# A change to a kernel

A Trainium2 kernel in raw Bass for eight cores. Each change is traced through the code before it is run; then its result is given, and at the end why.

## The inputs

From the reference program:

~~~python
D_MODEL = 1024
BATCH = 1
SEQ = 512
DEPTH = 2
DEC_BATCH = 8
DEC_SEQ = 4
PAST_LEN = 4096
PAGE_SIZE = 128
N_EVEN = (DEPTH + 1) // 2
N_ODD = DEPTH // 2
D_A = D_MODEL // 2
CONV_W = 31
D_B = D_MODEL // 2
POOL_WINDOWS = (2, 4, 8, 16)
N_POOL_GROUPS = len(POOL_WINDOWS)
POOL_G = D_B // N_POOL_GROUPS
MAX_WIN = max(POOL_WINDOWS)
D_C = D_MODEL
H_C = 8
DH_C = D_C // H_C
CHUNK = 128
D_FF = 4 * D_MODEL
N_MOD = 6
EPS = 1e-6
kernel_name = "hybrid_conv_pool_gmlp_decoder_step"
_drawn_inputs = setup_inputs
def setup_inputs(seed: int = 0) -> dict:
    key = jax.random.key(seed)
    ks = iter(jax.random.split(key, 40))
    f32 = jnp.float32
    nrm = lambda shape, s: jax.random.normal(next(ks), shape, f32) * s
    gain = lambda shape: 1.0 + nrm(shape, 0.1)
    return {
        "x_prompt": nrm((BATCH, SEQ, D_MODEL), 1.0),
        "x_sample": nrm((DEC_BATCH, DEC_SEQ, D_MODEL), 1.0),
        "c_prompt": nrm((BATCH, D_MODEL), 1.0),
        "c_sample": nrm((DEC_BATCH, D_MODEL), 1.0),
        "state_conv": nrm((N_EVEN, DEC_BATCH, CONV_W - 1, D_A), 0.5),
        "state_pool": nrm((N_EVEN, DEC_BATCH, MAX_WIN - 1, D_B), 1.0),
        "w_ada": nrm((DEPTH, D_MODEL, N_MOD * D_MODEL), 0.5 * D_MODEL ** -0.5),
        "b_ada": nrm((DEPTH, N_MOD * D_MODEL), 0.1),
        "g_mix": gain((DEPTH, D_MODEL)),
        "g_ffn": gain((DEPTH, D_MODEL)),
        "w_in_ab": nrm((N_EVEN, D_MODEL, 2 * D_A + D_B), D_MODEL ** -0.5),
        "w_dw": nrm((N_EVEN, CONV_W, D_A), CONV_W ** -0.5),
        "b_dw": nrm((N_EVEN, D_A), 0.02),
        "g_conv_ln": gain((N_EVEN, D_A)),
        "b_conv_ln": nrm((N_EVEN, D_A), 0.02),
        "w_pool": nrm((N_EVEN, N_POOL_GROUPS, POOL_G, POOL_G), POOL_G ** -0.5),
        "s_pool": gain((N_EVEN, D_B)),
        "w_out_ab": nrm((N_EVEN, D_A + D_B, D_MODEL), (D_A + D_B) ** -0.5),
        "w_in_c": nrm((N_ODD, D_MODEL, 2 * D_C), D_MODEL ** -0.5),
        "g_v_ln": gain((N_ODD, D_C)),
        "b_v_ln": nrm((N_ODD, D_C), 0.02),
        "w_spatial": nrm((N_ODD, H_C, CHUNK, CHUNK), CHUNK ** -0.5),
        "b_spatial": gain((N_ODD, H_C, CHUNK)),
        "w_out_c": nrm((N_ODD, D_C, D_MODEL), D_C ** -0.5),
        "w_ffn1": nrm((DEPTH, D_MODEL, D_FF), D_MODEL ** -0.5),
        "w_ffn2": nrm((DEPTH, D_FF, D_MODEL), D_FF ** -0.5),
        "g_final": gain((D_MODEL,)),
    }
def setup_inputs(seed=0):
    import zlib
    import numpy as np
    out = dict(_drawn_inputs(seed))
    spreads = {}
    factors = {'b_dw': 8.0, 'g_conv_ln': 3.177, 'b_conv_ln': 23.103, 'b_v_ln': 2.96, 's_pool': 2.822}
    for name, (base, spread) in spreads.items():
        noise = np.random.default_rng([zlib.crc32(name.encode()), seed]).standard_normal(out[name].shape)
        drawn = base * np.exp(spread * noise) if base else spread * noise
        out[name] = __import__('jax').numpy.asarray(drawn.astype(out[name].dtype))
    for name, factor in factors.items():
        out[name] = (out[name] * factor).astype(out[name].dtype)
    return out
~~~

## The kernel

This version passes the check below. Parts that the changes do not touch are left out, as marked.

~~~python
from contextlib import ExitStack
import numpy as np
import concourse.bass as bass
from concourse import mybir
ALU = mybir.AluOpType
ACT = mybir.ActivationFunctionType
F32 = mybir.dt.float32
F32R = mybir.dt.float32r
CORES = 8
P = 128
D = 1024
KT = D // P
# ... lines 13 to 17 left out
DA = D // 2
AT = DA // P
TAPS = 31
HIST = TAPS - 1
PHIST = 15
WINDOWS = (2, 4, 8, 16)
REACH = max(WINDOWS)
FF = 4 * D
QUARTERS = FF // D
HEADS = 8
EPS = 1e-6
NMOD = 6
SH1, SC1, GT1, SH2, SC2, GT2 = range(NMOD)
KINDS = {SH1: 0, SC1: 1, SH2: 2, SC2: 3}
HALO = 32
# ... lines 33 to 35 left out
USED = SECOND + SEQ_S
GROUPS = 4
GW = D // GROUPS
BANK = 512
# ... lines 40 to 44 left out
DVE_TILES = AT - 2
POOL_TILE, ACT_TILE = AT - 2, AT - 1
POOL_DIAGS, ACT_DIAGS = 2 * D // P, 8
CONV_STEPS = DVE_TILES * TAPS + 1
OUT_AB_ORDER = (2, 3, 0, 1)
# ... lines 50 to 52 left out
V_WDW = V_BDW + AT
V_GCLN = V_WDW + TAPS * AT
V_BCLN, V_SPOOL = V_GCLN + AT, V_GCLN + 2 * AT
V_ALL = V_SPOOL + AT
C_IDENT, C_SEL = 0, P
C_BAND = 2 * P
C_BAND_HALO = C_BAND + AT * P
C_MASK, C_MASK_HALO = C_BAND_HALO + AT * REACH, C_BAND_HALO + AT * REACH + 1
C_BS = C_MASK_HALO + 1
C_ALL = C_BS + HEADS
# ... lines 63 to 67 left out
        instruction.then_inc(self.sem, 1)
        self.n += 1
    def after(self):
        self.eng.wait_ge(self.sem, self.n)
def transposed_behind(order):
    return {order.index(("ffn2", layer, q, 0)) - 2: q for layer in (order[0][1],) for q in range(QUARTERS)}
def ffn_order(layer):
    steps = [("ffn1", 0), ("ffn1", 1), ("ffn2", 0), ("ffn1", 2), ("ffn2", 1), ("ffn1", 3), ("ffn2", 2), ("ffn2", 3)]
    return [(name, layer, q, c) for name, q in steps for c in range(4)]
def stream_order():
    def ada(layer, *kinds):
# ... lines 79 to 87 stand in the diff
BLOCK_OF = {name: n for n, name in enumerate(ORDER)}
SPLITS = [n for n, name in enumerate(ORDER) if name[0] != "ada"]
SPLIT_OF = {ORDER[n]: s for s, n in enumerate(SPLITS)}
BY_BANK = (("out_ab", OUT_AB_ORDER[-1]), ("out_c", 3), *[("ffn2", layer, QUARTERS - 1, 3) for layer in range(2)])
def psum_uses():
# ... lines 93 to 102 stand in the diff
        return [f(0), f(1), *t(0), (("ffn", layer), "Y"), f(2), *t(1), f(3), *t(2), *t(3)]
    uses += ffn(0)
    uses += [("g_v", "F1"), (("ada", 1, SC1), "F0"), ("b_v", "F1"), (("xt", N_ODD, 0), "T0"), (("xt", N_ODD, 1), "T1"),
             ("g_final", "Y"), (("ada", 1, GT1), "F1"),
             ("in_v", "F0"), ("in_u", "F1"), ("spatial", "F0"), (("gate", 1, GT1), "Y"), (("ada", 1, SH2), "F1"),
             (("yt", 0), "T0"), (("yt", 1), "T1"), ("out_c", "Y"),
             (("ada", 1, SC2), "F0"), (("xt", N_FFN1, 0), "T0"), (("xt", N_FFN1, 1), "T1"),
             (("ada", 1, GT2), "F1"), (("gate", 1, GT2), "Y")]
    uses += ffn(1)
    count, of = {}, {}
    for name, region in uses:
        of[name] = (region, count.get(region, 0))
# ... lines 115 to 117 left out
def last_block(name):
    if name == "out_ab":
        return BLOCK_OF[(name, OUT_AB_ORDER[-1])]
    if name in ("in_ab", "in_v", "in_u", "out_c"):
        return BLOCK_OF[(name, 3)]
    if name == "in_ab_halo":
        return BLOCK_OF[("in_ab", 3)]
    if name == "in_pool":
        return BLOCK_OF[("in_pool", 1)]
# ... lines 127 to 133 left out
def full_counts():
    count, of = {}, {}
    for name, (region, _) in USE_OF.items():
# ... lines 137 to 141 left out
PIECES = [(N_X, 0), (N_X, 1), ("mix", "pooled"), ("mix", "convolved"), (N_FFN0, 0), (N_FFN0, 1),
# ... lines 143 to 153 left out
def decoder_step(nc, I, O):
    ctx = ExitStack()
    with ctx:
        def sb(name, shape, dt=F32, where=ctx):
            return where.enter_context(nc.sbuf_tensor(name, shape, dt))
        def sem(name):
            return ctx.enter_context(nc.semaphore(name))
        raw = sb("raw", [P, RING, BLOCK])
# ... lines 162 to 166 left out
        h_hi = sb("h_hi", [P, KT, P], F32R)
        h_lo = sb("h_lo", [P, KT, P], F32R)
# ... lines 169 to 174 left out
        slot = sb("slot", [P, C_ALL])
# ... lines 176 to 184 left out
        with ExitStack() as zone:
            x_halo = sb("x_halo", [HALO, D], where=zone)
            h_halo = sb("h_halo", [P, KT, HALO], where=zone)
            hist = sb("hist", [P, D], where=zone)
            hist_halo = sb("hist_halo", [P, 2, P], where=zone)
# ... lines 190 to 202 left out
        conv_n = acc.rearrange("p j c -> p (j c)")
# ... lines 204 to 228 left out
        sig_ready, tok_ready, a_ready, conv_step = sem("sig_ready"), sem("tok_ready"), sem("a_ready"), sem("conv_step")
# ... lines 230 to 236 left out
        def at(name):
            return region[USE_OF[name][0]]
        def full(eng, name):
            n = last_block(name)
            if n is None:
                eng.wait_ge(psum_full[USE_OF[name][0]], FULL_OF[name])
            else:
                eng.wait_ge(block_used, n + 1)
# ... lines 245 to 248 left out
        def freed(name):
            return psum_free[USE_OF[name][0]]
# ... lines 251 to 254 left out
        def _(sp):
# ... lines 256 to 271 left out
            sp.dma_start(slot[:, C_IDENT:C_IDENT + P], I["slot"][:, C_IDENT:C_IDENT + P]).then_inc(ident_loaded, 16)
# ... lines 273 to 275 left out
            sp.dma_start(slot[:, C_SEL:], I["slot"][:, C_SEL:]).then_inc(slot_loaded, 16)
            sp.wait_ge(zeroed, 2)
            sp.dma_start(hist[0:USED, :], I["hist"]).then_inc(hist_loaded, 16)
            sp.dma_start(hist_halo[:, :, :], I["hist_halo"]).then_inc(hist_loaded, 16)
# ... lines 280 to 286 left out
            for b in range(2):
                sp.wait_ge(out_ready[b], 1)
                cols = slice(b * BANK, (b + 1) * BANK)
                sp.dma_start(O["y"][:, cols], xn[:, cols]).then_inc(y_stored, 16)
# ... lines 291 to 294 left out
        def _(pool):
# ... lines 296 to 299 left out
            g.memset(hist[:, :], 0.0).then_inc(zeroed, 1)
# ... lines 301 to 312 left out
            pool.wait_ge(tok_ready, 4)
            g.dma_start(O["state"][0:USED, :], hist[0:USED, :]).then_inc(state_stored, 16)
            g.dma_start(O["state"][USED:USED + HIST, :], hist[P - HIST:P, :]).then_inc(state_stored, 16)
            g.dma_start(O["state_halo"], hist_halo[:, :, :]).then_inc(state_stored, 16)
# ... lines 317 to 319 left out
        def _(pe):
            def take(name):
                r_name, n = USE_OF[name]
                if n:
                    pe.wait_ge(psum_free[r_name], n)
                return region[r_name]
            def give(name, mm):
                mm.then_inc(psum_full[USE_OF[name][0]], 1)
            def piece_ready(name):
                pe.wait_ge(piece_lo, PIECE_OF[name] + 1)
            def transposes(name, src, rows_in):
                out = take(name)
                for i, ap in enumerate(src):
                    mm = nc.tensor.transpose(out[0:ap.shape[1], 0, i * rows_in:(i + 1) * rows_in], ap,
                                             ident[0:rows_in, 0:rows_in])
                give(name, mm)
# ... lines 336 to 339 left out
            def broadcast(name, i):
                out = take(name)
                for b in range(2):
                    mm = nc.tensor.matmul(out[:, b, :], ones[:, :], rows[:, i, b * BANK:(b + 1) * BANK], start=True, stop=True)
                give(name, mm)
            def ada(layer, i, lo=0, hi=4):
                out = take(("ada", layer, i)) if lo == 0 else at(("ada", layer, i))
                for c in range(lo, hi):
                    n = BLOCK_OF[("ada", layer, i, c)]
                    raw_landed(pe, n)
                    for kk in range(2):
                        k = 2 * c + kk
                        for grp in range(GROUPS):
                            src = kk * D + grp * GW
                            mm = nc.tensor.matmul(out[32 * grp:32 * grp + 32, 0, 0:GW], cT[:, k, :],
                                                  raw[:, n % RING, src:src + GW], start=(k == 0), stop=(k == KT - 1),
                                                  skip_group_check=True)
                    mm.then_inc(block_used, 1)
            def gate(layer, i, n):
                out = take(("gate", layer, i))
                pe.wait_ge(gate_rows_ready, n + 1)
                for grp in (0, 2, 1, 3):
# ... lines 362 to 364 left out
                    mm = nc.tensor.matmul(out[:, grp // 2, grp % 2 * GW:(grp % 2 + 1) * GW], slot[part, C_SEL:C_SEL + P],
                                          gate_rows[part, n % 2, :], start=True, stop=True, skip_group_check=True)
                    if grp == 2:
                        mm.then_inc(gate_half, 1)
                give(("gate", layer, i), mm)
            def product(name, out, k0, act, first, last, signal=True):
                s, by_bank = SPLIT_OF[name], name in BY_BANK
                banks = out.shape[1]
                for half in range(2):
                    parts_ready(pe, s, half)
                    n = (2 * s + half) % HALVES
                    w = (w_hi[:, n, :], w_lo[:, n, :])
                    for piece in range(2):
                        b, kk = (half, piece) if by_bank else (piece, half) if banks == 2 else (0, 2 * half + piece)
                        for i, (a, c) in enumerate(((0, 0), (0, 1), (1, 0))):
                            mm = nc.tensor.matmul(out[:, b, :], act[a][:, k0 + kk, :], w[c][:, piece * BANK:(piece + 1) * BANK],
                                                  start=(first and kk == 0 and i == 0),
                                                  stop=(last and kk == 4 // banks - 1 and i == 2), skip_group_check=True)
                    if half == 0:
                        mm.then_inc(half_used, 1)
                    elif signal:
                        mm.then_inc(block_used, 1)
            def halo_product(name, out, k0, parts, first, last):
                n = BLOCK_OF[name]
                w = raw[:, n % RING, :].rearrange("p (k v g n) -> p k g v n", v=parts, g=GROUPS, n=P)
                kts = w.shape[1]
                for kk in range(kts):
                    for grp in range(GROUPS):
                        mm = nc.tensor.matmul(out[32 * grp:32 * grp + 32, 0:parts * P], h_halo[:, k0 + kk, :], w[:, kk, grp],
                                              start=(first and kk == 0), stop=(last and kk == kts - 1), skip_group_check=True)
                mm.then_inc(block_used, 1)
# ... lines 396 to 401 left out
            def ffn(layer, norm):
                order = ffn_order(layer)
                behind = transposed_behind(order)
                outs = {}
                for n, (name, _, q, c) in enumerate(order):
                    if name == "ffn1":
                        if c == 0:
                            outs[q] = take(("f", layer, q))
                        if q == 0 and c in (0, 2):
                            piece_ready((norm, c // 2))
                        product(order[n], outs[q], 2 * c, (h_hi, h_lo), c == 0, c == 3)
                    else:
                        if q == 0 and c == 0:
                            outs["sum"] = take(("ffn", layer))
                        if c in (0, 2):
                            piece_ready(("ft", layer, q, c // 2))
                        parts = (h_hi, h_lo) if q == QUARTERS - 1 else (ft_hi, ft_lo)
                        product(order[n], outs["sum"], 2 * c, parts, q == 0 and c == 0, q == QUARTERS - 1 and c == 3)
                    if layer == 0 and n == 1:
                        ada(1, SH1, 2, 4)
                    if n in behind:
                        q = behind[n]
                        pe.wait_ge(square_ready, layer * QUARTERS + q + 1)
                        for b in range(2):
                            parts = [r[:, q % 2, k * P:(k + 1) * P] for k in range(4 * b, 4 * b + 4)]
                            transposes(("ft", layer, q, b), parts, P)
            pe.wait_ge(c_silu, 1)
            ada(0, SH1)
            pe.wait_ge(ident_loaded, 16)
            norm_transposes(N_X, xn)
            ada(0, SC1, 0, 2)
            pe.wait_ge(xn_ready, XN_OF[N_HALO] + 1)
            transposes("halo_t", [x_halo[:, k * P:(k + 1) * P] for k in range(KT)], HALO)
            ada(0, SC1, 2, 4)
            out, out_halo = take("in_ab"), take("in_ab_halo")
            for c in range(4):
                if c in (0, 2):
                    piece_ready((N_X, c // 2))
                product(("in_ab", c), out, 2 * c, (h_hi, h_lo), c == 0, c == 3, signal=False)
                if c == 0:
# ... lines 442 to 464 stand in the diff
                    first = HALO - HIST + tap
                    for bank, tile, matrix, n, ready, used in (
                            (0, POOL_TILE, pool_diag, POOL_DIAGS, pool_diag_ready, pool_diag_used),
                            (1, ACT_TILE, diag, ACT_DIAGS, diag_ready, diag_used)):
                        pe.wait_ge(ready, tap + 1)
                        mm = nc.tensor.matmul(conv[:, bank, 0:P], matrix[:, tap % n, :], a_ext[:, tile, first:first + P],
                                              start=(tap == 0), stop=(tap == TAPS - 1), skip_group_check=True)
                        if tap < TAPS - 1:
                            mm.then_inc(used, 1)
# ... lines 474 to 480 stand in the diff
            for i in range(AT):
# ... lines 482 to 507 stand in the diff
            mixer_product(3)
            ada(0, GT2)
            ada(1, SH1, 0, 2)
            norm_transposes(N_FFN0, xn)
            gate(0, GT2, 1)
            ffn(0, N_FFN0)
            pe.wait_ge(const_ready, 3)
            pe.wait_ge(rows_loaded, 16)
            broadcast("g_v", 0)
            ada(1, SC1, 0, 3)
            broadcast("b_v", 1)
            ada(1, SC1, 3, 4)
            norm_transposes(N_ODD, xn)
            broadcast("g_final", 2)
            ada(1, GT1, 0, 2)
            piece_ready((N_ODD, 1))
            projection("in_v", (h_hi, h_lo), lambda: ada(1, GT1, 2, 4))
            projection("in_u", (h_hi, h_lo))
            out = take("spatial")
            pe.wait_ge(ws_masked, 1)
            pe.wait_ge(v_ready, 1)
            for i in range(HEADS):
                mm = nc.tensor.matmul(out[:, i // 4, i % 4 * P:(i % 4 + 1) * P], ws_t[:, i, :], v[:, i * P:(i + 1) * P],
                                      start=True, stop=True, skip_group_check=True)
            give("spatial", mm)
            gate(1, GT1, 2)
            ada(1, SH2, 0, 3)
# ... lines 535 to 537 left out
            ada(1, SH2, 3, 4)
            piece_ready(("yt", 1))
            projection("out_c", (h_hi, h_lo))
            ada(1, SC2)
            ada(1, GT2, 0, 1)
            norm_transposes(N_FFN1, xn)
            ada(1, GT2, 1, 4)
            gate(1, GT2, 3)
            ffn(1, N_FFN1)
        @block.scalar
        def _(act):
            own = Own(act, act_step)
            sc = nc.scalar
            def half_hi(name, half):
                n, s = BLOCK_OF[name], SPLIT_OF[name]
                if s >= 2 and half == 0:
                    act.wait_ge(half_used, s - 1)
                elif s >= 2:
                    act.wait_ge(block_used, SPLITS[s - 2] + 1)
                raw_landed(act, n)
                sc.activation(w_hi[:, (2 * s + half) % HALVES, :], raw[:, n % RING, half * D:(half + 1) * D], ACT.Copy)\
                  .then_inc(hi_ready, 1)
            def weights_hi(name):
                for half in range(2):
                    half_hi(name, half)
            def four_hi(name, lo=0, hi=4):
                for c in range(lo, hi):
                    weights_hi((name, c))
# ... lines 566 to 579 left out
            def made_hi(dst, src, name):
                if name in MADE_OF:
                    act.wait_ge(piece_made, MADE_OF[name] + 1)
                sc.activation(dst, src, ACT.Copy).then_inc(piece_hi, 1)
            def norm_pieces_hi(layer, norm, sh, sc_):
# ... lines 585 to 593 left out
                act.sem_inc(freed(name), 1)
# ... lines 595 to 601 left out
            def copy_out(dst, name, signal=None):
                full(act, name)
                sc.activation(dst, wide(at(name)), ACT.Copy).then_inc(freed(name), 1)
            def ffn_hi(layer, lo, hi):
                for name in ffn_order(layer)[lo:hi]:
                    weights_hi(name)
            def diagonals(lo, hi):
                for tap in range(lo, hi):
                    if tap >= ACT_DIAGS:
                        act.wait_ge(diag_used, tap - ACT_DIAGS + 1)
                    w = V_WDW + tap * AT + ACT_TILE
                    sc.activation(diag[:, tap % ACT_DIAGS, :], ident, ACT.Copy, scale=vec[:, w:w + 1]).then_inc(diag_ready, 1)
            def ffn(layer):
                order = ffn_order(layer)
                behind = transposed_behind(order)
                for n in range(len(order)):
                    if n in behind:
                        q = behind[n]
                        psum_pieces_hi(h_hi if q == QUARTERS - 1 else ft_hi, [("ft", layer, q, b) for b in range(2)])
                    name, _, q, c = order[n]
                    if name == "ffn1" and c == 3:
                        f = ("f", layer, q)
                        full(act, f)
                        if layer or q >= 2:
                            before = (layer, q - 2) if q >= 2 else (layer - 1, q + 2)
                            act.wait_ge(psum_full["T1"], FULL_OF[("ft", *before, 1)])
                        elif q == 0:
                            act.wait_ge(state_stored, 16 * 3)
                        sc.activation(r[:, q % 2, :], wide(at(f)), ACT.Relu).then_inc(relu_ready, 1)
                        act.wait_ge(relu_ready, layer * QUARTERS + q + 1)
                        act.sem_inc(freed(f), 1)
                        sc.activation(r[:, q % 2, :], r[:, q % 2, :], ACT.Square).then_inc(square_ready, 1)
                    if n + AHEAD < len(order):
                        weights_hi(order[n + AHEAD])
            act.wait_ge(c_loaded, 16)
            sc.activation(c_sig[:, :, :], c_rows[:, :, :], ACT.Sigmoid).then_inc(c_sigmoid, 1)
            act.wait_ge(const_ready, 3)
            std(N_X)
            std(N_HALO)
            weights_hi(("in_ab", 0))
# ... lines 642 to 653 stand in the diff
            full(act, "a_halo_t")
            sc.activation(a_ext[:, :, 0:HALO], at("a_halo_t")[:, 0, 0:AT * HALO].rearrange("p (j t) -> p j t", j=AT),
                          ACT.Copy).then_inc(a_ready, 1)
# ... lines 657 to 662 stand in the diff
            act.sem_inc(freed("pool_d"), 1)
            diagonals(ACT_DIAGS, TAPS // 2)
            full(act, "pool_mix")
            for i in range(AT):
                own.step(sc.activation(h[:, AT + i, :], at("pool_mix")[:, 0, i * P:(i + 1) * P], ACT.Copy,
                                       scale=vec[:, V_SPOOL + i:V_SPOOL + i + 1]))
            own.after()
            act.sem_inc(freed("pool_mix"), 1)
# ... lines 671 to 688 stand in the diff
            added_std(0, N_FFN0)
            norm_pieces_hi(0, N_FFN0, SH2, SC2)
            ffn_hi(0, 0, 2)
            copy_out(gates[:, 1, :], ("gate", 0, GT2))
            ffn_hi(0, 2, AHEAD)
            ffn(0)
            copy_out(g_v, "g_v")
            added_std(1, N_ODD)
            copy_out(b_v, "b_v")
            norm_pieces_hi(1, N_ODD, SH1, SC1)
            copy_out(g_final, "g_final")
            four_hi("in_v")
            four_hi("in_u")
            std(N_V)
            full(act, "in_u")
            sc.activation(u[:, :], wide(at("in_u")), ACT.Copy).then_inc(u_ready, 1)
            act.wait_ge(u_ready, 1)
            act.sem_inc(freed("in_u"), 1)
            copy_out(gates[:, 0, :], ("gate", 1, GT1))
            psum_pieces_hi(h_hi, [("yt", 0), ("yt", 1)])
            four_hi("out_c")
            added_std(2, N_FFN1)
            norm_pieces_hi(1, N_FFN1, SH2, SC2)
            ffn_hi(1, 0, 1)
            copy_out(gates[:, 1, :], ("gate", 1, GT2))
# ... lines 714 to 716 left out
            for b in range(2):
                act.wait_ge(x_added, 2 * len(GATED) - 1 + b)
                cols = slice(b * BANK, (b + 1) * BANK)
                own.step(sc.activation(xn[:, cols], x[:, cols], ACT.Square, scale=D ** -0.5, accum_out=squares[b]))
# ... lines 721 to 729 left out
        def _(dve):
            own = Own(dve, dve_step)
            dv = nc.vector
            def half_lo(name, half):
                n, s = BLOCK_OF[name], SPLIT_OF[name]
                dve.wait_ge(hi_ready, 2 * s + half + 1)
                buf = (2 * s + half) % HALVES
                dv.tensor_tensor(w_lo[:, buf, :], raw[:, n % RING, half * D:(half + 1) * D],
                                 w_hi[:, buf, :].bitcast(F32), ALU.subtract).then_inc(lo_ready, 1)
            def weights_lo(name):
                for half in range(2):
                    half_lo(name, half)
            def four_lo(name, lo=0, hi=4):
                for c in range(lo, hi):
                    weights_lo((name, c))
# ... lines 745 to 752 left out
            def mean_square(norm, rows_in=P):
                joined(norm, 2, rows_in)
                mean, var, out = [stat[0:rows_in, norm, i:i + 1] for i in (12, 13, 14)]
                dv.scalar_tensor_tensor(out, mean, mean, var, ALU.mult, ALU.add).then_inc(var_ready, 1)
            def variance(norm, halves):
                moments(norm, halves)
                joined(norm, len(halves))
                dv.tensor_copy(stat[:, norm, 14:15], stat[:, norm, 13:14]).then_inc(var_ready, 1)
# ... lines 761 to 768 left out
            def normalise(norm, dst, src, rows_in=P):
                dv.tensor_scalar(dst, src, inverse_root(norm, rows_in), None, ALU.mult).then_inc(xn_ready, 1)
            def modulation(layer, i):
                name, kind = ("ada", layer, i), KINDS[i]
                full(dve, name)
                own.after()
                dv.transpose(mod_t.rearrange("p k c -> p (k c)"), at(name)[:, 0, 0:GW]).then_inc(freed(name), 1)
                dve.wait_ge(freed(name), USE_OF[name][1] + 1)
                dst = mod[:, layer, kind]
                bias = vec[:, V_BADA + (layer * len(KINDS) + kind) * KT:][:, 0:KT].unsqueeze(2).broadcast_to([P, KT, 2])
                own.step(dv.tensor_tensor(dst, mod_t[:, :, 0:2], bias, ALU.add))
                if i in (SC1, SC2):
                    gain = vec[:, (V_GMIX if i == SC1 else V_GFFN) + layer * KT:][:, 0:KT]
                    own.after()
                    own.step(dv.scalar_tensor_tensor(dst, dst, 1.0, gain.unsqueeze(2).broadcast_to([P, KT, 2]),
                                                     ALU.add, ALU.mult))
            def gate(layer, i, n):
# ... lines 786 to 790 left out
                dve.sem_inc(freed(name), 1)
            def modulated(layer, norm, sh, sc):
                own.after()
                dve.sem_inc(mod_ready, 1)
                shift, scale = mod[:, layer, KINDS[sh]], mod[:, layer, KINDS[sc]]
                for b in range(2 if norm == N_X else 1):
                    ks, name = slice(4 * b, 4 * b + 4), ("xt", norm, b)
                    full(dve, name)
                    parts = [(h[:, ks, lo:hi], at(name)[:, 0, :].rearrange("p (k t) -> p k t", t=P)[:, :, lo:hi],
# ... lines 800 to 804 left out
                    dve.sem_inc(freed(name), 1)
# ... lines 806 to 808 left out
                    dve.sem_inc(piece_made, 1)
            def piece(dst_lo, src, dst_hi, name):
                dve.wait_ge(piece_hi, PIECE_OF[name] + 1)
                return dv.tensor_tensor(dst_lo, src, dst_hi.bitcast(F32), ALU.subtract).then_inc(piece_lo, 1)
# ... lines 813 to 816 left out
            def psum_pieces_lo(lo, hi, names):
                for b, name in enumerate(names):
# ... lines 819 to 822 left out
                    dve.sem_inc(freed(name), 1)
            def add(cols):
                dv.tensor_tensor(x[:, cols], x[:, cols], xn[:, cols], ALU.add).then_inc(x_added, 1)
            def gated_add(name, n):
                gate_name = (("gate", 0, GT1), ("gate", 0, GT2), ("gate", 1, GT1), ("gate", 1, GT2))[n]
                dve.wait_ge(freed(gate_name), USE_OF[gate_name][1] + 1)
                dve.wait_ge(half_used, SPLIT_OF[ORDER[last_block(name)]] + 1)
                def product(cols):
                    out = wide(at(name))
                    own.step(dv.tensor_tensor(xn[:, cols], out[:, cols], gates[:, n % 2, cols], ALU.mult))
# ... lines 833 to 838 left out
                add(SECOND_BANK)
                dve.sem_inc(freed(name), 1)
            def ffn_lo(layer, lo, hi):
                for name in ffn_order(layer)[lo:hi]:
                    weights_lo(name)
            def ffn(layer):
                order = ffn_order(layer)
                behind = transposed_behind(order)
                for n in range(len(order)):
                    if n in behind:
                        q = behind[n]
                        lo, hi = (h_lo, h_hi) if q == QUARTERS - 1 else (ft_lo, ft_hi)
                        psum_pieces_lo(lo, hi, [("ft", layer, q, b) for b in range(2)])
                    if n + AHEAD < len(order):
                        weights_lo(order[n + AHEAD])
                    if layer == 0 and n == 0:
                        modulation(1, SH1)
            dve.wait_ge(c_sigmoid, 1)
            dve.wait_ge(const_ready, 1)
            dv.tensor_tensor(cT[:, :, 0:2], c_rows[:, :, :], c_sig[:, :, :], ALU.mult).then_inc(c_silu, 1)
# ... lines 859 to 867 left out
            modulation(0, SH1)
            modulation(0, SC1)
            modulated(0, N_X, SH1, SC1)
            piece(h_lo[:, 0:4, :], h[:, 0:4, :], h_hi[:, 0:4, :], (N_X, 0))
            weights_lo(("in_ab", 0))
            piece(h_lo[:, 4:, :], h[:, 4:, :], h_hi[:, 4:, :], (N_X, 1))
            shift, scale = [mod[:, 0, KINDS[i], :, 0:1].broadcast_to([P, KT, HALO]) for i in (SH1, SC1)]
            full(dve, "halo_t")
            dv.tensor_tensor(h_halo[:, :, :], at("halo_t")[:, 0, 0:KT * HALO].rearrange("p (k t) -> p k t", k=KT), scale,
                             ALU.mult).then_inc(freed("halo_t"), 1)
# ... lines 878 to 884 stand in the diff
                     (hist_halo[:, 0, :], hist_halo[:, 1, :], slot[:, C_MASK_HALO:C_MASK_HALO + 1], sig_halo, "in_ab_halo", P))
            for i, (past, _, mask, sigmoid, name, cols) in enumerate(parts):
                dve.wait_ge(sig_ready, i + 1)
# ... lines 888 to 898 stand in the diff
                        n = tap * DVE_TILES + j
                        src = a_ext[:, j, HALO - HIST + tap:HALO - HIST + tap + P]
                        w = vec[:, V_WDW + tap * AT + j:V_WDW + tap * AT + j + 1]
                        if tap == 0:
                            dv.tensor_scalar(acc[:, j, :], src, w, vec[:, V_BDW + j:V_BDW + j + 1], ALU.mult, ALU.add)\
                              .then_inc(conv_step, 1)
                        else:
                            dve.wait_ge(conv_step, n - DVE_TILES + 1)
# ... lines 907 to 915 stand in the diff
            bias = vec[:, V_BDW + DVE_TILES:V_BDW + AT].unsqueeze(2).broadcast_to([P, AT - DVE_TILES, P])
# ... lines 917 to 931 stand in the diff
                own.step(dv.tensor_scalar(affine[:, j, :], at("conv_n")[:, 1, j * P:(j + 1) * P], gain, bias, ALU.mult, ALU.add))
            own.after()
# ... lines 934 to 941 stand in the diff
            gated_add("out_ab", 0)
            normalise(N_FFN0, xn[:, :], x[:, :])
            gate(0, GT2, 1)
            modulated(0, N_FFN0, SH2, SC2)
            norm_pieces_lo(N_FFN0)
            ffn_lo(0, 0, AHEAD)
            ffn(0)
            gated_add(("ffn", 0), 1)
            normalise(N_ODD, xn[:, :], x[:, :])
            modulation(1, SC1)
            modulated(1, N_ODD, SH1, SC1)
            norm_pieces_lo(N_ODD)
            four_lo("in_v")
            gate(1, GT1, 2)
            four_lo("in_u")
            full(dve, "in_v")
            variance(N_V, [at("in_v")[:, b, :] for b in range(2)])
            own.step(dv.tensor_scalar(v[:, :], wide(at("in_v")), stat[:, N_V, 12:13], inverse_root(N_V),
                                      ALU.subtract, ALU.mult))
            own.after()
            dve.sem_inc(freed("in_v"), 1)
            own.step(dv.tensor_tensor(v[:, :], v[:, :], g_v, ALU.mult))
            own.after()
            dv.tensor_tensor(v[:, :], v[:, :], b_v, ALU.add).then_inc(v_ready, 1)
            full(dve, "spatial")
            dve.wait_ge(u_ready, 1)
            for i in range(HEADS):
                cols = slice(i * P, (i + 1) * P)
                own.step(dv.scalar_tensor_tensor(u[:, cols], at("spatial")[:, i // 4, i % 4 * P:(i % 4 + 1) * P],
                                                 slot[:, C_BS + i:C_BS + i + 1], u[:, cols], ALU.add, ALU.mult))
            own.after()
            dve.sem_inc(freed("spatial"), 1)
            dve.sem_inc(y_ready, 1)
            psum_pieces_lo(h_lo, h_hi, [("yt", 0), ("yt", 1)])
            four_lo("out_c")
            modulation(1, SH2)
            gated_add("out_c", 2)
            normalise(N_FFN1, xn[:, :], x[:, :])
            modulation(1, SC2)
# ... lines 981 to 988 left out
            dv.tensor_tensor(u[:, SECOND_BANK], x[:, SECOND_BANK], g_final[:, SECOND_BANK], ALU.mult).then_inc(scaled, 1)
            rstd = inverse_root(N_FINAL)
            dve.sem_inc(rstd_ready, 1)
# ... lines 992 to 999 left out
    I = {n: nc.dram_tensor(f"in_{n}", s, F32, kind="ExternalInput").ap() for n, s in ins.items()}
# ... lines 1001 to 1003 left out
def weight_block(w, name):
    kind, c = name[0], name[-1]
    if kind == "ada":
        _, layer, i, _ = name
# ... lines 1008 to 1018 left out
    elif kind == "ffn1":
        _, layer, q, _ = name
        b = w["w_ffn1"][layer][ROWS * c:ROWS * (c + 1), q * D:(q + 1) * D]
    elif kind == "ffn2":
        _, layer, q, _ = name
# ... lines 1024 to 1054 left out
def kernel(**inputs):
# ... lines 1056 to 1073 left out
    for core in ROLES:
        x, x_halo = np.zeros((P, D), f32), np.zeros((HALO, D), f32)
        hist, hist_halo = np.zeros((USED, D), f32), np.zeros((HALO, D), f32)
        slot = slot_constants(core)
# ... lines 1078 to 1097 left out
        hist_halo = np.ascontiguousarray(hist_halo.reshape(HALO, 2, GROUPS, P).transpose(2, 0, 1, 3).reshape(P, 2, P))
# ... lines 1099 to 1112 left out
        for at in (0, SECOND):
# ... lines 1114 to 1120 left out
~~~

## The check

Each version is built for the chip and then run in the instruction-level simulator with its race detector on. The run must end, and the outputs must be finite and agree with the reference within bounds. A version can fail by a data race, a semaphore race, a deadlock, NaN or inf, wrong values, a read of memory that it has not written, or a refusal by the build. The simulator fills memory that was never written with NaN and refuses most reads of bytes that still belong to an earlier tile.

## Change 1, to the kernel above

~~~diff
--- before.py
+++ after.py
@@ -79,9 +79,10 @@
         return [("ada", layer, i, c) for i in kinds for c in range(4)]
     def four(name):
         return [(name, c) for c in range(4)]
-    gate1, shift1, ffn0 = ada(1, GT1), ada(1, SH1), ffn_order(0)
-    return [*ada(0, SH1, SC1), *four("in_ab"), ("in_pool", 0), ("in_pool", 1), *ada(0, SH2, SC2, GT1),
-            *[("out_ab", c) for c in OUT_AB_ORDER], *ada(0, GT2), *shift1[:2], *ffn0[:2], *shift1[2:], *ffn0[2:],
+    gate0, gate1, shift1, ffn0 = ada(0, GT1), ada(1, GT1), ada(1, SH1), ffn_order(0)
+    out_ab = [("out_ab", c) for c in OUT_AB_ORDER]
+    return [*ada(0, SH1, SC1), *four("in_ab"), ("in_pool", 0), ("in_pool", 1), *ada(0, SH2, SC2), *gate0[:1],
+            *out_ab[:2], *gate0[1:], *out_ab[2:], *ada(0, GT2), *shift1[:2], *ffn0[:2], *shift1[2:], *ffn0[2:],
             *ada(1, SC1), *gate1[:2], *four("in_v")[:2], *gate1[2:], *four("in_v")[2:], *four("in_u"), *ada(1, SH2),
             *four("out_c"), *ada(1, SC2), *ada(1, GT2), *ffn_order(1)]
 ORDER = stream_order()
@@ -93,10 +94,10 @@
     uses = [(("ada", 0, SH1), "F1"), (("xt", N_X, 0), "T0"), (("xt", N_X, 1), "T1"), (("ada", 0, SC1), "Y"),
             ("halo_t", "F0"),
             ("in_ab", "F0"), ("in_ab_halo", "Y"), ("in_pool", "F1"),
-            ("a_t", "T1"), ("a_halo_t", "F0"), (("ada", 0, SH2), "T0"), ("pool_d", "F1"), ("conv_pe", "F0"),
-            ("pool_mix", "Y"), (("ada", 0, SC2), "T1"), (("ada", 0, GT1), "F1"), (("gate", 0, GT1), "F1"),
-            ("conv_t", "T0"), ("out_ab", "Y"),
-            ("conv_n", "F0"), (("ada", 0, GT2), "F0"), (("ada", 1, SH1), "F1"),
+            ("a_t", "T1"), ("a_halo_t", "F0"), ("conv_pe", "F0"), ("pool_d", "F1"),
+            ("pool_mix", "Y"), (("ada", 0, SH2), "T1"), ("conv_t", "T0"), (("ada", 0, SC2), "F1"),
+            ("conv_n", "F0"), (("ada", 0, GT1), "T1"), ("out_ab", "Y"), (("gate", 0, GT1), "F1"),
+            (("ada", 0, GT2), "F0"), (("ada", 1, SH1), "F1"),
             (("xt", N_FFN0, 0), "T0"), (("xt", N_FFN0, 1), "T1"), (("gate", 0, GT2), "Y")]
     def ffn(layer):
         f, t = (lambda q: (("f", layer, q), f"F{q % 2}")), (lambda q: [(("ft", layer, q, b), f"T{b}") for b in range(2)])
@@ -442,23 +443,14 @@
                     pe.wait_ge(halo_made, 1)
                 halo_product(("in_ab", c), out_halo[:, 0, :], 2 * c, 2, c == 0, c == 3)
             out = take("in_pool")
-            for c in range(2):
-                product(("in_pool", c), out[:, 0:1, :], 4 * c, (h_hi, h_lo), c == 0, c == 1, signal=False)
-                halo_product(("in_pool", c), out[:, 1, :], 4 * c, 1, c == 0, c == 1)
+            product(("in_pool", 0), out[:, 0:1, :], 0, (h_hi, h_lo), True, False, signal=False)
+            pe.wait_ge(tok_ready, 1)
+            transposes("a_t", [hist[:, j * P:(j + 1) * P] for j in range(AT)], P)
+            halo_product(("in_pool", 0), out[:, 1, :], 0, 1, True, False)
             pe.wait_ge(tok_ready, 2)
-            transposes("a_t", [hist[:, j * P:(j + 1) * P] for j in range(AT)], P)
             transposes("a_halo_t", [hist_halo[:, 0, :]], P)
-            ada(0, SH2)
-            out = take("pool_d")
-            pe.wait_ge(tok_ready, 4)
-            for i in range(AT):
-                cols = slice(DA + i * P, DA + (i + 1) * P)
-                nc.tensor.matmul(out[:, 0, i * P:(i + 1) * P], hist[:, cols], slot[:, C_BAND + i * P:C_BAND + (i + 1) * P],
-                                 start=True, stop=False, skip_group_check=True)
-                mm = nc.tensor.matmul(out[:, 0, i * P:i * P + REACH], hist_halo[:, 1, :],
-                                      slot[:, C_BAND_HALO + i * REACH:C_BAND_HALO + (i + 1) * REACH], start=False, stop=True,
-                                      skip_group_check=True)
-            give("pool_d", mm)
+            product(("in_pool", 1), out[:, 0:1, :], 4, (h_hi, h_lo), False, True, signal=False)
+            halo_product(("in_pool", 1), out[:, 1, :], 4, 1, False, True)
             conv = take("conv_pe")
             def convolve(lo, hi):
                 for tap in range(lo, hi):
@@ -474,7 +466,18 @@
                         elif bank:
                             give("conv_pe", mm)
             pe.wait_ge(a_ready, 2)
-            convolve(0, TAPS // 2)
+            convolve(0, 4)
+            out = take("pool_d")
+            pe.wait_ge(tok_ready, 4)
+            for i in range(AT):
+                cols = slice(DA + i * P, DA + (i + 1) * P)
+                nc.tensor.matmul(out[:, 0, i * P:(i + 1) * P], hist[:, cols], slot[:, C_BAND + i * P:C_BAND + (i + 1) * P],
+                                 start=True, stop=False, skip_group_check=True)
+                mm = nc.tensor.matmul(out[:, 0, i * P:i * P + REACH], hist_halo[:, 1, :],
+                                      slot[:, C_BAND_HALO + i * REACH:C_BAND_HALO + (i + 1) * REACH], start=False, stop=True,
+                                      skip_group_check=True)
+            give("pool_d", mm)
+            convolve(4, TAPS // 2)
             out = take("pool_mix")
             pe.wait_ge(pool_w_loaded, 16)
             pe.wait_ge(d_ready, 1)
@@ -482,26 +485,27 @@
                 mm = nc.tensor.matmul(out[:, 0, i * P:(i + 1) * P], w_pool[:, i, :], d[:, i, :], start=True, stop=True,
                                       skip_group_check=True)
             give("pool_mix", mm)
-            ada(0, SC2, 0, 2)
+            ada(0, SH2, 0, 2)
             convolve(TAPS // 2, TAPS)
-            ada(0, SC2, 2, 4)
+            ada(0, SH2, 2, 4)
             pe.wait_ge(conv_step, CONV_STEPS)
             transposes("conv_t", [acc[:, j, :] for j in range(AT)], P)
-            ada(0, GT1, 0, 3)
-            piece_ready(("mix", "pooled"))
-            out = take("out_ab")
-            def mixer_product(i):
-                c = OUT_AB_ORDER[i]
-                product(("out_ab", c), out, 2 * c, (h_hi, h_lo), i == 0, i == 3)
+            ada(0, SC2)
             pe.wait_ge(xn_ready, XN_OF[N_CONV] + 1)
             out_n = take("conv_n")
             for bank in range(2):
                 for j in range(AT):
                     mm = nc.tensor.transpose(out_n[:, bank, j * P:(j + 1) * P], conv_n[:, j * P:(j + 1) * P], ident)
             give("conv_n", mm)
-            ada(0, GT1, 3, 4)
+            ada(0, GT1, 0, 1)
+            piece_ready(("mix", "pooled"))
+            out = take("out_ab")
+            def mixer_product(i):
+                c = OUT_AB_ORDER[i]
+                product(("out_ab", c), out, 2 * c, (h_hi, h_lo), i == 0, i == 3)
             mixer_product(0)
             mixer_product(1)
+            ada(0, GT1, 1, 4)
             piece_ready(("mix", "convolved"))
             mixer_product(2)
             gate(0, GT1, 0)
@@ -642,12 +646,14 @@
             for b in range(2):
                 made_hi(h_hi[:, 4 * b:4 * b + 4, :], h[:, 4 * b:4 * b + 4, :], (N_X, b))
             four_hi("in_ab", 1, 4)
-            four_hi("in_pool", 0, 2)
+            weights_hi(("in_pool", 0))
+            half_hi(("in_pool", 1), 0)
             table_of(ACT.Sigmoid)
-            diagonals(0, ACT_DIAGS)
             full(act, "in_ab")
             sc.activation(sig[:, :], at("in_ab")[:, 1, :], ACT.Sigmoid).then_inc(sig_ready, 1)
             sc.activation(sig_halo[:, :], at("in_ab_halo")[:, 0, P:2 * P], ACT.Sigmoid).then_inc(sig_ready, 1)
+            half_hi(("in_pool", 1), 1)
+            diagonals(0, 4)
             full(act, "a_t")
             sc.activation(a_ext[:, :, HALO:HALO + P], at("a_t")[:, 0, :].rearrange("p (j t) -> p j t", j=AT), ACT.Copy)\
               .then_inc(a_ready, 1)
@@ -657,6 +663,7 @@
             act.wait_ge(a_ready, 2)
             act.sem_inc(freed("a_t"), 1)
             act.sem_inc(freed("a_halo_t"), 1)
+            diagonals(4, ACT_DIAGS)
             full(act, "pool_d")
             sc.activation(d[:, :, :], at("pool_d")[:, 0, :].rearrange("p (j t) -> p j t", j=AT), ACT.Copy).then_inc(d_ready, 1)
             act.wait_ge(d_ready, 1)
@@ -671,18 +678,18 @@
             act.sem_inc(piece_made, 1)
             made_hi(h_hi[:, AT:, :], h[:, AT:, :], ("mix", "pooled"))
             diagonals(TAPS // 2, TAPS)
-            for c in (2, 3):
-                weights_hi(("out_ab", c))
             table_of(ACT.Sqrt)
             std(N_CONV)
             table_of(ACT.Sigmoid)
+            weights_hi(("out_ab", 2))
             full(act, "conv_n")
             for j in range(AT):
                 sc.activation(affine_sig[:, j, :], at("conv_n")[:, 0, j * P:(j + 1) * P], ACT.Sigmoid,
                               bias=vec[:, V_BCLN + j:V_BCLN + j + 1], scale=vec[:, V_GCLN + j:V_GCLN + j + 1])\
                     .then_inc(affine_ready, 1)
+            weights_hi(("out_ab", 3))
+            made_hi(h_hi[:, 0:AT, :], h[:, 0:AT, :], ("mix", "convolved"))
             weights_hi(("out_ab", 0))
-            made_hi(h_hi[:, 0:AT, :], h[:, 0:AT, :], ("mix", "convolved"))
             weights_hi(("out_ab", 1))
             table_of(ACT.Sqrt)
             copy_out(gates[:, 0, :], ("gate", 0, GT1))
@@ -878,7 +885,8 @@
             dve.wait_ge(freed("halo_t"), USE_OF["halo_t"][1] + 1)
             dv.tensor_tensor(h_halo[:, :, :], h_halo[:, :, :], shift, ALU.add).then_inc(halo_made, 1)
             four_lo("in_ab", 1, 4)
-            four_lo("in_pool", 0, 2)
+            weights_lo(("in_pool", 0))
+            half_lo(("in_pool", 1), 0)
             dve.wait_ge(slot_loaded, 16)
             dve.wait_ge(hist_loaded, 32)
             parts = ((hist[:, 0:DA], hist[:, DA:D], slot[:, C_MASK:C_MASK + 1], sig, "in_ab", DA),
@@ -888,11 +896,7 @@
                 dv.tensor_tensor(sigmoid[:, :], at(name)[:, 0, 0:cols], sigmoid[:, :], ALU.mult).then_inc(freed(name), 1)
                 dve.wait_ge(freed(name), USE_OF[name][1] + 1)
                 dv.scalar_tensor_tensor(past, sigmoid[:, :], mask, past, ALU.mult, ALU.add).then_inc(tok_ready, 1)
-            full(dve, "in_pool")
-            for i, (_, past, mask, _, _, cols) in enumerate(parts):
-                dv.scalar_tensor_tensor(past, at("in_pool")[:, i, 0:cols], mask, past, ALU.mult, ALU.add).then_inc(tok_ready, 1)
-            dve.wait_ge(tok_ready, 4)
-            dve.sem_inc(freed("in_pool"), 1)
+            half_lo(("in_pool", 1), 1)
             def convolve(lo, hi):
                 for tap in range(lo, hi):
                     for j in range(DVE_TILES):
@@ -907,9 +911,14 @@
                             dv.scalar_tensor_tensor(acc[:, j, :], src, w, acc[:, j, :], ALU.mult, ALU.add)\
                               .then_inc(conv_step, 1)
             dve.wait_ge(a_ready, 2)
-            split = TAPS * 3 // 4
-            convolve(0, split)
-            modulation(0, SH2)
+            early, split = 5, TAPS * 3 // 4
+            convolve(0, early)
+            full(dve, "in_pool")
+            for i, (_, past, mask, _, _, cols) in enumerate(parts):
+                dv.scalar_tensor_tensor(past, at("in_pool")[:, i, 0:cols], mask, past, ALU.mult, ALU.add).then_inc(tok_ready, 1)
+            dve.wait_ge(tok_ready, 4)
+            dve.sem_inc(freed("in_pool"), 1)
+            convolve(early, split)
             piece(h_lo[:, AT:, :], h[:, AT:, :], h_hi[:, AT:, :], ("mix", "pooled"))
             convolve(split, TAPS)
             full(dve, "conv_pe")
@@ -917,15 +926,14 @@
             dv.tensor_tensor(acc[:, DVE_TILES:, :], at("conv_pe")[:, :, 0:P], bias, ALU.add).then_inc(conv_step, 1)
             dve.wait_ge(conv_step, CONV_STEPS)
             dve.sem_inc(freed("conv_pe"), 1)
-            weights_lo(("out_ab", 2))
             full(dve, "conv_t")
             variance(N_CONV, [at("conv_t")[:, 0, :]])
-            weights_lo(("out_ab", 3))
+            modulation(0, SH2)
             dv.tensor_scalar(conv_n[:, :], at("conv_t")[:, 0, :], stat[:, N_CONV, 12:13], inverse_root(N_CONV),
                              ALU.subtract, ALU.mult).then_inc(xn_ready, 1)
             dve.wait_ge(xn_ready, XN_OF[N_CONV] + 1)
             dve.sem_inc(freed("conv_t"), 1)
-            modulation(0, SC2)
+            weights_lo(("out_ab", 2))
             full(dve, "conv_n")
             for j in range(AT):
                 gain, bias = vec[:, V_GCLN + j:V_GCLN + j + 1], vec[:, V_BCLN + j:V_BCLN + j + 1]
@@ -934,8 +942,10 @@
             dve.wait_ge(affine_ready, AT)
             dve.sem_inc(freed("conv_n"), 1)
             dv.tensor_tensor(h[:, 0:AT, :], affine[:, :, :], affine_sig[:, :, :], ALU.mult).then_inc(piece_made, 1)
+            weights_lo(("out_ab", 3))
+            piece(h_lo[:, 0:AT, :], h[:, 0:AT, :], h_hi[:, 0:AT, :], ("mix", "convolved"))
             weights_lo(("out_ab", 0))
-            piece(h_lo[:, 0:AT, :], h[:, 0:AT, :], h_hi[:, 0:AT, :], ("mix", "convolved"))
+            modulation(0, SC2)
             dve.wait_ge(bias_loaded, 16 * GROUPS)
             gate(0, GT1, 0)
             weights_lo(("out_ab", 1))
~~~

### Trace

**Step 1. The diff in order.**
- `stream_order`: the blocks after SC2 become GT1 chunk 0, out_ab 2 and 3, GT1 chunks 1 to 3, out_ab 0 and 1.
- `psum_uses`: SH2 goes T0 to T1, SC2 T1 to F1, GT1 F1 to T1. `conv_n` is listed before `out_ab`.
- PE: the `a_t` transposes come between the two products of in_pool 0 on `tok_ready` 1. `a_halo_t` follows on 2, then in_pool 1, taps 0-3, `pool_d`, taps 4-14.
- PE: SH2 is split around the second convolution. SC2 runs whole before `conv_n`. GT1 chunk 0 precedes mixer 0 and 1, and chunks 1-3 follow them.
- ACT: `half_hi` of in_pool 1 is split around the sigmoids, `diagonals` becomes 0-3 and 4-7, and the out_ab conversions move.
- DVE: `half_lo` is split in the same way. The in_pool additions move after 5 taps, and `modulation` SH2/SC2, `weights_lo` and `piece` move.

**Step 2. Block numbers.** ada SH1, SC1 are 0-7; in_ab 8-11; in_pool 12, 13; SH2 14-17; SC2 18-21; GT1.0 is 22; out_ab 2, 3 are 23, 24; GT1.1-3 are 25-27; out_ab 0, 1 are 28, 29; GT2 is 30-33. PE increments `block_used` in this same order: 12, 13, 14-15, 16-17, 18-21, 22, 23, 24, 25-27, 28, 29. Every `full` by block therefore counts the right matmul. The ring size and SP loop are left out.

**Step 3. PSUM uses against PE order.**
- F0: halo_t 0, in_ab 1, a_halo_t 2, conv_pe 3, conv_n 4, GT2 5.
- F1: SH1 0, in_pool 1, pool_d 2, SC2 3, gate GT1 4, SH1 of layer 1 at 5.
- T0: xt 0, conv_t 1, xt of FFN0 2.
- T1: xt 0, a_t 1, SH2 2, GT1 3, xt of FFN0 4.
- Y: SC1 0, in_ab_halo 1, pool_mix 2, out_ab 3, gate GT2 4.

PE takes each region in that order. The index passed to `take` is the number of releases needed, and each earlier use has exactly one release.

**Step 4. Can the early `a_t` deadlock?** PE has finished in_ab and in_pool 0's main product and waits for `tok_ready` 1. DVE needs `half_lo(("in_pool", 1), 0)`, which waits `hi_ready` 2*5+0+1 = 11. ACT's `half_hi` there has s = 5 and waits `half_used` 4, met by in_ab 3's first half. ACT then waits for in_ab (block_used 12) and gives `sig_ready` 1 and 2. None of these waits needs in_pool 0's halo product. The chain ends at DVE's `tok_ready` 1.

**Step 5. Is `tok_ready` 1 enough for `a_t`?** The transposes read `hist[:, 0:DA]`. The first loop trip writes exactly `past = hist[:, 0:DA]` and increments on completion. Later trips write `hist_halo[:, 0]`, then `hist[:, DA:D]` and `hist_halo[:, 1]`, disjoint columns. `a_halo_t` waits 2 and `pool_d` waits 4. DVE alone increments, and its queue is strict FIFO.

**Step 6. in_pool accumulation across the inserted transposes.** The main product uses F1's bank 0, the halo product bank 1, and the transposes T1 and F0. The first-matmul flag clears only its own bank, as the Trainium skill's PSUM page says, so the partial sums survive. `start` is True only for chunk 0 at kk 0 and `stop` comes at chunk 1. Block 12's `block_used` comes from its halo product, after both main halves, so raw and w buffers are not released early.

**Step 7. in_pool 1, second half.** ACT waits `block_used` SPLITS[3]+1 = 12, already met. DVE reads it on `hi_ready` 12 after two tokens. PE needs `lo_ready` for it after `a_halo_t`, whose take wants in_ab released (DVE, first token). No cycle.

**Step 8. Convolution, first trips.** `a_ready` 2 needs both full transposes. ACT has made diagonals 0-3 before `full(act, "a_t")`, so PE taps 0-3 (waits 1-4) run. ACT then makes 4-7 with no wait, then waits for pool_d. PE takes pool_d after taps 0-3; that needs in_pool freed and `tok_ready` 4. DVE reaches those after 5 taps of its own, which need only `a_ready` and `conv_step`. PE passed in_pool 1 before its taps, so block_used 14 arrives.

**Step 9. Middle and last taps.** ACT after pool_d makes 8-14; tap 14 waits `diag_used` 7, which PE supplies in taps 4-14. Pool_mix follows on both sides. Taps 15-30 wait `diag_used` 8 to 23 the same way. DVE split = 23: `piece` pooled needs `piece_hi` from after pool_mix, which needs only the fourth token from DVE. `conv_step` reaches 2*31+1 = 63. The Pool engine's diagonal loop is left out.

**Step 10. DVE around the normalisation.** SH2 is complete on PE before conv_t. `modulation(0, SH2)` waits its block 17, transposes T1 and waits `freed` T1 = 3. It lies between `variance` and the normalising op. Column 12 was already covered by `joined`, and `inverse_root` has its own lines left out; modulation touches only `mod_t` and `mod`. PE needs F1 freed 3 times for SC2: SH1, in_pool, pool_d, all earlier. PE then waits for `xn_ready`, which DVE can give without SC2.

**Step 11. out_ab halves and h pieces.** The splits are s = 6 (c 2), 7 (c 3), 8 (c 0), 9 (c 1); ACT and DVE both convert in this order.
- c 2 waits `half_used` 5 and block 13: met.
- c 3 waits 6 and block 14: met.
- c 0 waits 7 and `block_used` 24, given by mixer 0, which needs the pooled piece and c 2 only.
- c 1 waits 8 and 25, given by mixer 1, whose `weights_lo` for c 3 precedes DVE's convolved piece.

Does ACT overwrite h_hi under mixer 0 or 1? They read k0 = 4 and 6, tiles 4-7; the convolved piece writes `0:AT`, tiles 0-3. Disjoint. ACT's `made_hi` waits `piece_made`, issued by DVE before it waits for c 3.

**Step 12. GT1, SC2 and the gate.** GT1.0 takes T1 at 3 releases, the third by `modulation(0, SH2)`. Chunks 1-3 reuse it through `at` with lo = 1, and nothing else touches T1 meanwhile. The gate takes F1 at 4, the fourth from `modulation(0, SC2)`, which DVE runs after `weights_lo` of c 0. That needs mixer 0 only, so PE at mixer 2 is never holding it. DVE's gate then waits for block 27, issued before mixer 2. ACT's c 1 halves precede its copy of the gate; no cycle. xt of FFN0 takes T1 after the gate's release.

**Step 13. Buffer aliasing.** `a_ext` and `acc` are now written while PE may still read `h_halo` and h for in_pool 1; before, all of in_pool preceded them. `h_halo` is its own tensor in the zone; the declarations of `acc` and `a_ext` are left out, and no printed line shows an overlap. Banks: conv_n's bank 0 is read by ACT and bank 1 by DVE, and PE then works in T1 and Y.

**Step 14. Weighing.** No printed wait forms a cycle and every release count fits. The riskiest new access is the `a_t` read of hist after only one token, closed by `pe.wait_ge(tok_ready, 1)` and the column split. The remaining risk lies in hidden declarations and the Pool engine's unseen loop. A pass is forecast.

Verdict before the run: it passes the check (chance of passing: 86 in 100).

### Result

The version passed the check. It also gave the right result on a Trainium2 chip.

## Why change 1 passed

A near version failed with a data race:

~~~text
RaceCondition: Single-core race (core 0)
READ(raw) without proper synchronization with prior op WRITE(raw) that updates raw_full1 to 64, but this READ only waited on raw_full1 >= 48. The prior op is SDMA packets on HWDGE queue of SP (qSPDynamicHW) engines 0,1,2,3,4,5,6,7,8,9,10,11,12,13,14,15 (#49 on engine 0).
Prior Instruction I-120 :  SP DMACopy out=[dt.float32@raw_set+2048:[[22528, 128], [1, 2048]]] in=[dt.float32@in_stream_set+8912896:[[2048, 128], [1, 2048]]] queue=qSPDynamicHW mode=Copy oob_is_err=True cce_op=AluOpType.bypass single_packet=False ant_dge_precooked=True  update:S[raw_full1]+=16
[cut]
~~~

From that version to this one:

~~~diff
--- before.py
+++ after.py
@@ -80,7 +80,8 @@
     def four(name):
         return [(name, c) for c in range(4)]
-    gate1, shift1, ffn0 = ada(1, GT1), ada(1, SH1), ffn_order(0)
-    return [*ada(0, SH1, SC1), *four("in_ab"), ("in_pool", 0), ("in_pool", 1), *ada(0, SH2, SC2, GT1),
-            *[("out_ab", c) for c in OUT_AB_ORDER], *ada(0, GT2), *shift1[:2], *ffn0[:2], *shift1[2:], *ffn0[2:],
+    gate0, gate1, shift1, ffn0 = ada(0, GT1), ada(1, GT1), ada(1, SH1), ffn_order(0)
+    out_ab = [("out_ab", c) for c in OUT_AB_ORDER]
+    return [*ada(0, SH1, SC1), *four("in_ab"), ("in_pool", 0), ("in_pool", 1), *ada(0, SH2, SC2), *gate0[:1],
+            *out_ab[:2], *gate0[1:], *out_ab[2:], *ada(0, GT2), *shift1[:2], *ffn0[:2], *shift1[2:], *ffn0[2:],
             *ada(1, SC1), *gate1[:2], *four("in_v")[:2], *gate1[2:], *four("in_v")[2:], *four("in_u"), *ada(1, SH2),
             *four("out_c"), *ada(1, SC2), *ada(1, GT2), *ffn_order(1)]
~~~

The easiest place to break was the match between `stream_order` and the order in which PE finishes blocks. `block_used` is a bare count: block n counts as read once it reaches n + 1. PE now runs `ada(0, GT1, 0, 1)`, two mixer products, then `ada(0, GT1, 1, 4)`. The line `*out_ab[:2], *gate0[1:], *out_ab[2:]` numbers them the same way: 22, then 23 and 24, then 25 to 27.

The near version kept `*ada(0, SH2, SC2, GT1)` ahead of all out_ab blocks, so GT1 was 22 to 25 and out_ab 26 to 29. After GT1 chunk 0 the count was 23. The first mixer product, block 26, made it 24, although block 23 (GT1 chunk 1) was still unread.

The message fits. Offset 8912896 / 262144 is block 34, and the row of 22528 / 2048 gives 11 slots, so blocks 1, 12, 23 and 34 share slot 1. `raw_full1` reaches 48 with block 23 and 64 with block 34. The reader that waited only for 48 is likely PE's matmul on GT1 chunk 1; its name is cut. SP's refill wait is left out, but a wait for 24 fits.

The deciding rule follows from the bare count in the printed code and from the message, since the refill wait itself is not printed: a ring slot released by count needs blocks consumed in stream order.

The trace in hindsight. The forecast was right. Step 2 decided it: it numbered GT1.0 as 22, out_ab as 23, 24, 28 and 29, and found that PE increments `block_used` in that order. It applied this to `full` only and left the ring refill, the fault of the near version, to the unprinted SP loop. Step 14 then named the `a_t` read as the riskiest access; that read is sound but is not what the near run tests. The recounted numbers hold, among them `conv_step` 63, `diag_used` 7 and 23, and the out_ab waits on 13, 14, 24 and 25. Steps 9, 10 and 13 leaned on left-out lines: the Pool diagonals, `inverse_root`, and the declarations of `acc` and `a_ext`. The passing run settles those doubts for the simulator, and the chip result was right too.

To carry over. When a change moves the consumer of a streamed block on PE, renumber the stream and compare it with the order of `block_used` increments, because a count releases a ring slot by position and not by block name. Check both the `full` waits and the refill of each slot.
